# A change to a kernel

A Trainium2 kernel in raw Bass. Each change is traced through the code before it is run; then its result is given, and at the end why.

## The inputs

From the reference program:

~~~python
D_MODEL = 2048
BATCH = 1
SEQ = 256
DEPTH = 2
MIX_WIDTH = D_MODEL
EPS = 1e-6
LRU_WIDTH = MIX_WIDTH // 2
LRU_BLOCKS = 8
LRU_BLOCK_W = LRU_WIDTH // LRU_BLOCKS
CONV_W = 4
LRU_C = 8.0
MLSTM_WIDTH = MIX_WIDTH // 2
MLSTM_HEADS = 4
MLSTM_DV = MLSTM_WIDTH // MLSTM_HEADS
MLSTM_DK = MLSTM_DV // 2
MLSTM_QK = MLSTM_HEADS * MLSTM_DK
MLSTM_CHUNK = 128
AB_IN = 2 * LRU_WIDTH + 2 * MLSTM_QK + 2 * MLSTM_WIDTH + 2 * MLSTM_HEADS
SB_HEADS = 16
SB_HEAD_DIM = MIX_WIDTH // SB_HEADS
SB_BLOCK = 128
FFN_HIDDEN = ((8 * D_MODEL // 3 + 255) // 256) * 256
kernel_name = "hybrid_rglru_mlstm_stickbreaking_adaln"
_drawn_inputs = setup_inputs
def setup_inputs(seed: int = 0) -> dict:
    key = jax.random.key(seed)
    ks = jax.random.split(key, 24)
    f32 = jnp.float32
    ne, no = (DEPTH + 1) // 2, DEPTH // 2
    def nrm(k, shape, scale):
        return jax.random.normal(k, shape, f32) * scale
    u = jax.random.uniform(ks[13], (ne, LRU_WIDTH), f32, 0.9, 0.999)
    mlstm_gate_b = jnp.stack([nrm(ks[14], (ne, MLSTM_HEADS), 0.1),
                              jax.random.uniform(ks[15], (ne, MLSTM_HEADS), f32, 3.0, 6.0)], axis=1)
    return {
        "x": nrm(ks[0], (BATCH, SEQ, D_MODEL), 1.0),
        "c": nrm(ks[1], (BATCH, D_MODEL), 1.0),
        "ada_w": nrm(ks[2], (DEPTH, 2, D_MODEL, 3 * D_MODEL), 0.5 * D_MODEL ** -0.5),
        "ada_b": nrm(ks[3], (DEPTH, 2, 3 * D_MODEL), 0.02),
        "norm_g": 1.0 + nrm(ks[4], (DEPTH, 2, D_MODEL), 0.02),
        "final_g": 1.0 + nrm(ks[5], (D_MODEL,), 0.02),
        "ffn_w1": nrm(ks[6], (DEPTH, D_MODEL, FFN_HIDDEN), D_MODEL ** -0.5),
        "ffn_w3": nrm(ks[7], (DEPTH, D_MODEL, FFN_HIDDEN), D_MODEL ** -0.5),
        "ffn_w2": nrm(ks[8], (DEPTH, FFN_HIDDEN, D_MODEL), FFN_HIDDEN ** -0.5),
        "ab_w_in": nrm(ks[9], (ne, D_MODEL, AB_IN), D_MODEL ** -0.5),
        "ab_w_out": nrm(ks[10], (ne, MIX_WIDTH, D_MODEL), MIX_WIDTH ** -0.5),
        "lru_conv_w": nrm(ks[11], (ne, CONV_W, LRU_WIDTH), CONV_W ** -0.5),
        "lru_conv_b": nrm(ks[12], (ne, LRU_WIDTH), 0.02),
        "lru_gate_w": nrm(ks[16], (ne, 2, LRU_BLOCKS, LRU_BLOCK_W, LRU_BLOCK_W), LRU_BLOCK_W ** -0.5),
        "lru_gate_b": nrm(ks[17], (ne, 2, LRU_WIDTH), 0.02),
        "lru_lambda": jnp.log(u) - jnp.log1p(-u),
        "mlstm_gate_b": mlstm_gate_b,
        "mlstm_norm_g": 1.0 + nrm(ks[18], (ne, MLSTM_WIDTH), 0.02),
        "sb_w_qkv": nrm(ks[19], (no, D_MODEL, 3 * SB_HEADS * SB_HEAD_DIM), D_MODEL ** -0.5),
        "sb_w_out": nrm(ks[20], (no, SB_HEADS * SB_HEAD_DIM, D_MODEL), (SB_HEADS * SB_HEAD_DIM) ** -0.5),
    }
def setup_inputs(seed=0):
    import zlib
    import numpy as np
    out = dict(_drawn_inputs(seed))
    spreads = {}
    factors = {'norm_g': 4.498,
     'final_g': 7.544,
     'lru_conv_b': 8.0,
     'lru_gate_b': 8.0,
     'mlstm_norm_g': 27.36}
    for name, (base, spread) in spreads.items():
        noise = np.random.default_rng([zlib.crc32(name.encode()), seed]).standard_normal(out[name].shape)
        drawn = base * np.exp(spread * noise) if base else spread * noise
        out[name] = __import__('jax').numpy.asarray(drawn.astype(out[name].dtype))
    for name, factor in factors.items():
        out[name] = (out[name] * factor).astype(out[name].dtype)
    return out
~~~

## The kernel

This version passes the check below. Parts that the changes do not touch are left out, as marked.

~~~python
from contextlib import ExitStack
import concourse.bass as bass
from concourse import mybir
ALU = mybir.AluOpType
ACT = mybir.ActivationFunctionType
AX = mybir.AxisListType
F32 = mybir.dt.float32
F32R = mybir.dt.float32r
P = 128
T = 256
D = 2048
KT = D // P
FFN = 5632
FT = FFN // P
EPS = 1e-6
HM = 4
DK = 128
DV = 256
DH = 128
LT = 8
LRU_C = 8.0
GROUPS = [16, 16, 12]
CH = 4
HALF = D // 2
HK = KT // 2
NEVER = -1e30
CREDIT = 4
NORM_STEP = 7
SPLIT_STEP = 12
EARLY = 2 * KT
UP = [2 * n // CH for n in GROUPS]
DOWN = KT // CH
FFN_BODIES = sum(UP) + DOWN * len(GROUPS)
IN0 = 0
OUT0 = IN0 + 10
FFN0 = OUT0 + DOWN
IN1 = FFN0 + FFN_BODIES
OUT1 = IN1 + 12
FFN1 = OUT1 + DOWN
BODIES = FFN1 + FFN_BODIES
LAST_UPDATE = [None, OUT0, FFN0 + FFN_BODIES - DOWN, OUT1, BODIES - DOWN]
UPDATES = {"out0": 0, "down0": KT, "out1": KT * 4, "down1": KT * 5}
STORED = {"qk": (0, 4, 0, 4, 1.0), "o": (8, 4, 8, 4, 1.0), "x_branch": (16, 4, 16, 4, 1.0),
          "y_branch": (24, 4, 24, 4, 1.0), "q": (0, 0, 32, 8, float(DH) ** -0.5), "k": (4, 0, 36, 8, 1.0)}
TOKENS = ("v", "vs")
def run_stream(eng, body, between):
    def bodies(first, count, kind, pair=0, units=0, q=0, i0=0):
        with eng.Fori(0, count) as i:
            body(i + first, kind, q, i + i0, i * (units // 2) + pair, units)
    def ffn(first, layer):
        up, down = f"up{layer}", f"down{layer}"
        def group(q, pair, units):
            b = q * (UP[0] + DOWN) + first
            peel = 0 if q else 1
            if peel:
                body(b, up, q, 0, pair, units, True)
            with eng.Fori(peel, UP[0]) as i:
                body(b + i, up, q, i, i + pair, units)
            units = 0 if layer else units
            with eng.Fori(0, DOWN) as i:
                body(b + UP[0] + i, down, q, i, i + (pair + UP[0]), units)
# ... lines 62 to 120 left out
def split_lead(n, s):
    return n + (s + 2) // CH, (s + 2) % CH
def bass_trunk(nc, xT, c_row, wts, ada, ada_b, norm_g, wgate, conv, lru_w, lru_b, lam, gate_b, mnorm_g, out):
    with ExitStack() as ctx:
        def sb(name, shape, dt=F32):
            return ctx.enter_context(nc.sbuf_tensor(name, shape, dt))
        def sem(name):
            return ctx.enter_context(nc.semaphore(name))
        ps = ctx.enter_context(nc.psum_tensor("ps", [P, 8, 512], F32))
# ... lines 130 to 133 left out
        whigh = sb("whigh", [P, 4, HALF], F32R)
        wlow = sb("wlow", [P, 4, HALF], F32R)
        adaw = sb("adaw", [P, 2, D])
        cact = sb("cact", [P, D])
        work = sb("work", [P, 34, T])
# ... lines 139 to 148 left out
        tri = sb("tri", [P, P])
        shut = sb("shut", [P, 2, P])
        pick = sb("pick", [P, HM, HM])
        epsb = sb("epsb", [P, 1])
        convw = sb("convw", [P, LT, 5])
        lrub = sb("lrub", [P, 2, LT])
        lamb = sb("lamb", [P, LT])
        lamt = sb("lamt", [P, 4, LT])
        lruc = sb("lruc", [P, 2, LT])
        mng = sb("mng", [P, 8])
        gb = sb("gb", [HM, 2])
        gcol = sb("gcol", [P, 2, HM])
        weight_loaded = [sem(f"weight_loaded{s}") for s in range(CH)]
        ada_loaded = [sem(f"ada_loaded{s}") for s in range(2)]
        names = """c_loaded norm_consts_loaded x_loaded small_loaded lru_w_loaded stored
            high_ready low_ready halves_multiplied chunks_evicted half_added half_stored
            unit_done mod_added c_ready consts_ready pick_ready
            square_step variance_ready std_ready rstd_ready rstd_spread slope_ready scaled_ready
            hn_high_ready hn_ready final_ready
            silu_ready hidden_product hidden_high hidden_ready
            gate_w_high gate_w_ready lam_abs lam_exp lam_ready
            gates_summed gate_halves gate_rows forget_abs forget_exp forget_log
            decay_rows gate_cols gate_cols_read m_scores_raw m_weights m_scored m_products m_floor_ready m_den_abs m_normed
            m_squared m_square_summed m_meansq m_roots m_rstd_rows m_rstd_spread o_ready m_gated m_out m_high
            conv_scaled conv_tap conv_ready lru_gates_ready lru_tanh lru_decay lru_a_ready lru_in_gated lru_root_in
            lru_roots lru_in lru_state gelu_ready lru_out lru_high mixer_low
                        s_scores s_abs s_exp1 s_log s_softplus s_masked s_logits s_probs
            s_out s_high s_low dve_chain pool_chain""".split()
        S = {n: sem(n) for n in names}
        QK, XC, X, Y = (work[:, i:i + 8, :] for i in (0, 8, 16, 24))
        GW = QK
        def flat(ap):
            return ap.rearrange("p a t -> p (a t)")
        def work_tile(i):
            return flat(work[:, bass.ds(i, 1), :])
        vtok = [flat(work[:, 16 + 4 * j:20 + 4 * j, :]) for j in range(2)]
# ... lines 185 to 188 left out
        def m_square_sum(h):
            return head2_squares[:, :] if h == 2 else work[:, 30 + h, :]
        s_vtok = flat(work[:, 12:16, :]).rearrange("p (j n) -> p j n", j=2)
        def s_soft(w):
            return flat(work[:, 16 + 3 * w:19 + 3 * w, :]).rearrange("p (h n) -> p h n", h=2)
        def s_tmp(w):
            return flat(work[:, 22 + 3 * w:25 + 3 * w, :]).rearrange("p (h n) -> p h n", h=2)
        def row(i):
            return work[0:HM, 9 + i if i < 6 else 26 + i, :]
# ... lines 198 to 203 left out
        def mod_vec(i, m=slice(0, KT)):
            return mod[:, i * KT:i * KT + KT][:, m]
        def units_count(v):
            return (v + 1) * KT
        def unit_place(u):
            slot = (u + 2) % 4
            if slot < 2:
                return adaw[:, slot, :], ada_loaded[slot], u // 4
            return raw[:, slot, :], weight_loaded[slot], u // 4
        EARLY_LOADS = EARLY // 4
        def weight_count(n, s):
            return (n + (EARLY_LOADS if s >= 2 else 0)) * 16 + 16
        block = ctx.enter_context(nc.Block())
        @block.sync
        def _(sp):
            sp.dma_start(cact[:, :], c_row.to_broadcast([P, D])).then_inc(S["c_loaded"], 16)
            sp.dma_start(mod[:, :], ada_b).then_inc(S["norm_consts_loaded"], 16)
            sp.dma_start(gains[:, :, :], norm_g).then_inc(S["norm_consts_loaded"], 16)
            def body(n, kind, q, i, pair, units, fresh=False, inner=None):
                for s in range(CH):
                    if units >= 0:
                        sp.wait_ge(S["low_ready"], n * 8 + 2 * s + 2)
                        sp.dma_start(raw[:, s, :], wts[bass.ds(n * CH + s + CH, 1), :, :].rearrange("a p n -> p (a n)"))\
                          .then_inc(weight_loaded[s], 16)
                    for u in range(s * units // CH, (s + 1) * units // CH):
                        sp.wait_ge(S["unit_done"], pair * 2 + u + 1)
                        sp.dma_start(adaw[:, u % 2, :], ada[bass.ds(pair * 2 + u, 1), :, :].rearrange("a p n -> p (a n)"))\
                          .then_inc(ada_loaded[u % 2], 16)
            def between(name, c):
                if name == "prologue":
                    for u in range(EARLY):
                        place, loaded, before = unit_place(u)
                        if before:
                            sp.wait_ge(S["unit_done"], u - 4 + 3)
                        sp.dma_start(place, ada[u, :, :]).then_inc(loaded, 16)
                        if u == 1:
                            sp.dma_start(x[:, :, :], xT).then_inc(S["x_loaded"], 16)
                        if u == 2 * SPLIT_STEP - 5:
                            for s in range(2):
                                sp.dma_start(raw[:, s, :], wts[s, :, :]).then_inc(weight_loaded[s], 16)
                    for s in range(2, CH):
                        sp.wait_ge(S["unit_done"], EARLY - 4 + (s - 2) + 3)
                        sp.dma_start(raw[:, s, :], wts[s, :, :]).then_inc(weight_loaded[s], 16)
                if name == "norm" and c == 4:
                    for j in range(4):
                        sp.wait_ge(S["final_ready"], 4 * j + 4)
                        sp.dma_start(out[:, 4 * j:4 * j + 4, :], x[:, 4 * j:4 * j + 4, :]).then_inc(S["stored"], 16)
                    sp.wait_ge(S["stored"], 64)
            run_stream(sp, body, between)
        @block.gpsimd
        def _(pool):
# ... lines 255 to 269 left out
            def squares(norm):
                if norm:
                    pool.wait_ge(S["variance_ready"], norm)
                    pool.wait_ge(S["chunks_evicted"], LAST_UPDATE[norm] * CH + 1 + CREDIT)
                else:
                    pool.wait_ge(S["x_loaded"], 16)
                pool.memset(squares_sum, 0.0).then_inc(S["square_step"], 1)
                def squared(m):
                    xm = x[:, bass.ds(m, 1), :].rearrange("p a t -> p (a t)")
                    if norm:
                        pool.wait_ge(S["chunks_evicted"], m + LAST_UPDATE[norm] * CH + 1 + CREDIT)
                    pool.wait_ge(S["square_step"], m * 2 + 32 * norm + 1)
                    pool.tensor_tensor(square, xm, xm, ALU.mult).then_inc(S["square_step"], 1)
                with pool.Fori(0, KT - 1) as m:
                    squared(m)
                    pool.wait_ge(S["square_step"], m * 2 + 32 * norm + 2)
                    pool.tensor_tensor(squares_sum, squares_sum, square, ALU.add).then_inc(S["square_step"], 1)
                squared(KT - 1)
            def between(name, c):
                if name == "norm":
                    squares(c)
                elif name == "scores":
                    for w in range(2):
                        pool.wait_ge(S["s_softplus"], c * 2 + w + 1)
                        for h in range(2):
                            for block in (slice(0, P), slice(T, T + P)):
                                m = s_soft(w)[:, h, block]
                                pool.affine_select(out=m, in_=m, compare_op=ALU.is_gt, fill=0.0, base=0,
                                                   pattern=[[1, P]], channel_multiplier=-1).then_inc(S["s_masked"], 1)
# ... lines 299 to 302 left out
                between("scores", g)
            between("norm", 3)
            between("norm", 4)
        @block.scalar
        def _(act):
            def split(n, s):
                act.wait_ge(weight_loaded[s], weight_count(n, s))
                for h in range(2):
                    act.wait_ge(S["halves_multiplied"], n * 8 + 2 * s + h + 1)
                    act.activation(whigh[:, (2 * s + h) % 4, :], raw[:, s, h * HALF:(h + 1) * HALF], ACT.Copy)\
                       .then_inc(S["high_ready"], 1)
            def body(n, kind, q, i, pair, units, fresh=False, inner=None):
                for s in range(CH):
                    if units >= 0 or s < 2:
                        split(*split_lead(n, s))
                    if kind in STORED:
                        first, tiles, number, numbers, factor = STORED[kind]
                        act.wait_ge(S["halves_multiplied"], n * 8 + 2 * s + 2 + CREDIT)
                        dst = work_tile(i * tiles + (first + s))
                        act.activation(dst, ps[:, s, T:2 * T], ACT.Copy, scale=factor)\
                           .then_inc(S["half_stored"], 1)
                    if kind[:2] == "up" and s % 2:
                        act.wait_ge(S["chunks_evicted"], n * CH + s + CREDIT)
                        act.activation(work[:, 2 + s // 2, :], work[:, s // 2, :], ACT.Silu).then_inc(S["silu_ready"], 1)
                    if s == 1 and inner:
                        between(*inner)
            def norm(i):
                act.wait_ge(S["consts_ready"], 5)
                act.activation(warm[:, :], epsb[:, :], ACT.Sqrt)
                act.wait_ge(S["variance_ready"], i + 1)
                act.activation(rstd[:, :], ps[:, 7, 0:2], ACT.Sqrt, scale=1.0 / D, bias=epsb[:, 0:1]).then_inc(S["std_ready"], 1)
                if i < 4:
                    for k in range(KT):
                        if i == 0 and k == 2 * (SPLIT_STEP - NORM_STEP):
                            split(0, 0)
                            split(0, 1)
                        act.wait_ge(S["scaled_ready"], KT * i + k + 1)
                        act.activation(hn[:, k, 0, :], work[:, k, :], ACT.Identity, bias=mod_vec(3 * i)[:, k:k + 1])\
                           .then_inc(S["hn_high_ready"], 1)
            def between(name, c):
                if name == "start":
                    act.wait_ge(S["c_loaded"], 16)
                    act.activation(cact[:, :], cact[:, :], ACT.Silu).then_inc(S["c_ready"], 1)
                    for dst, src in ((wg_raw[:, :, :], wgate), (convw[:, :, :], conv), (lrub[:, :, :], lru_b), (lamb[:, :], lam),
                                     (gb[:, :], gate_b), (mng[:, :], mnorm_g)):
                        act.dma_start(dst, src).then_inc(S["small_loaded"], 16)
                    act.wait_ge(S["small_loaded"], 16 * 6)
                    act.activation(wg[:, :, 0, :], wg_raw[:, :, :], ACT.Copy).then_inc(S["gate_w_high"], 1)
                    act.wait_ge(S["lam_abs"], 1)
                    act.activation(lamt[:, 1, :], lamt[:, 0, :], ACT.Exp, scale=-1.0).then_inc(S["lam_exp"], 1)
                elif name == "norm" and c:
                    norm(c)
                elif name == "prologue":
                    norm(0)
                elif name == "gate_rows":
                    act.wait_ge(S["forget_abs"], 1)
                    act.activation(row(2), row(1), ACT.Exp, scale=-1.0).then_inc(S["forget_exp"], 1)
                    act.wait_ge(S["forget_exp"], 1)
                    act.activation(row(2), row(2), ACT.Ln, bias=ones[0:HM, 0:1]).then_inc(S["forget_log"], 1)
# ... lines 362 to 380 left out
                elif name == "mlstm_out":
                    act.wait_ge(S["chunks_evicted"], (IN0 + 6) * CH + CREDIT)
                    act.activation(flat(XC), flat(XC), ACT.Tanh, scale=0.5).then_inc(S["o_ready"], 1)
                    act.wait_ge(S["m_gated"], 2)
                    act.dma_start(flat(GW), lru_w).then_inc(S["lru_w_loaded"], 16)
                    for j in range(0, 8, 4):
                        act.wait_ge(S["m_out"], j + 4)
                        act.activation(mid[:, j:j + 4, 0, :], XC[:, j:j + 4, :], ACT.Copy).then_inc(S["m_high"], 1)
                elif name == "conv":
                    act.wait_ge(S["mixer_low"], 2)
                    act.wait_ge(S["chunks_evicted"], (IN0 + 8) * CH + CREDIT)
                    for n in range(LT):
                        act.activation(XC[:, n, :], X[:, n, :], ACT.Identity, scale=convw[:, n, 3:4],
# ... lines 394 to 416 left out
                elif name == "lru_out":
                    y = flat(Y[:, 4 * c:4 * c + 4, :])
                    act.wait_ge(S["chunks_evicted"], (IN0 + 9 + c) * CH + CREDIT)
                    act.activation(y, y, ACT.Gelu_apprx_tanh).then_inc(S["gelu_ready"], 1)
                    for n in range(4 * c, 4 * c + 4):
                        act.wait_ge(S["lru_out"], n + 1)
                        act.activation(mid[:, 8 + n, 0, :], Y[:, n, :], ACT.Copy).then_inc(S["lru_high"], 1)
                elif name == "scores":
                    for w in range(2):
                        act.wait_ge(S["s_scores"], c * 2 + w + 1)
                        act.activation(s_tmp(w), ps[:, 4 + 2 * w:6 + 2 * w, 0:T + P], ACT.Abs).then_inc(S["s_abs"], 1)
                        act.wait_ge(S["s_abs"], c * 2 + w + 1)
                        act.activation(s_tmp(w), s_tmp(w), ACT.Exp, scale=-1.0).then_inc(S["s_exp1"], 1)
                        act.wait_ge(S["s_exp1"], c * 2 + w + 1)
                        act.activation(s_tmp(w), s_tmp(w), ACT.Ln, bias=ones[:, 0:1]).then_inc(S["s_log"], 1)
# ... lines 432 to 435 left out
                elif name == "values":
                    for w in range(2):
                        act.wait_ge(S["s_out"], c * 2 + w + 1)
                        act.activation(mid[:, bass.ds(c * 4 + 2 * w, 2), 0, :],
                                       ps[:, 4 + 2 * w, :].rearrange("p (h t) -> p h t", h=2), ACT.Copy).then_inc(S["s_high"], 1)
            run_stream(act, body, between)
        @block.vector
        def _(dve):
            links = [0]
            def link(ins):
                links[0] += 1
                ins.then_inc(S["dve_chain"], 1)
                dve.wait_ge(S["dve_chain"], links[0])
            def split(n, s):
                for h in range(2):
                    dve.wait_ge(S["high_ready"], n * 8 + 2 * s + h + 1)
                    half = (2 * s + h) % 4
                    dve.tensor_tensor(wlow[:, half, :], raw[:, s, h * HALF:(h + 1) * HALF], whigh[:, half, :].bitcast(F32),
                                      ALU.subtract).then_inc(S["low_ready"], 1)
            def add_unit(place, u, first):
                if u == 0 and first is not None:
                    dve.wait_ge(S["mod_added"], first)
                dve.tensor_tensor_reduce(out=place, in0=place, in1=cact[:, :], scale=1.0, scalar=0.0, op0=ALU.mult,
                                         op1=ALU.add, accum_out=dots[:, u:u + 1]).then_inc(S["unit_done"], 1)
            def add_to_mod(first, units):
                dve.wait_ge(S["unit_done"], first + units + 2)
                columns = mod[:, bass.ds(first, units)]
                dve.tensor_tensor(columns, columns, dots[:, 0:units], ALU.add).then_inc(S["mod_added"], units)
            def units_of(pair, units, s):
                for u in range(s * units // CH, (s + 1) * units // CH):
                    dve.wait_ge(ada_loaded[u % 2], (pair + (u // 2 - EARLY // 2 + EARLY_LOADS)) * 16 + 16)
                    add_unit(adaw[:, u % 2, :], u, pair * 2)
            def halves_sum(s):
                return ps[:, s, :].rearrange("p (h t) -> p t h", h=2)
            def sum_halves(dst, s):
                dve.tensor_reduce(dst, halves_sum(s), AX.X, ALU.add).then_inc(S["chunks_evicted"], 1)
            def update_x(n, s, kind, q, i):
                norm = {"out0": 0, "down0": 1, "out1": 2, "down1": 3}[kind]
                count = q * KT + i * CH + UPDATES[kind] + s
                m = bass.ds(i * CH + s, 1)
                gate = mod[:, bass.ds(i * CH + (s + (3 * norm + 2) * KT), 1)]
                dve.wait_ge(S["mod_added"], units_count(3 * norm + 2))
                tmp = work[:, 8 + s, :]
                xm = x[:, m, :].rearrange("p a t -> p (a t)")
                dve.scalar_tensor_tensor(tmp, ps[:, s, 0:T], gate, xm, ALU.mult, ALU.add).then_inc(S["half_added"], 1)
                dve.wait_ge(S["half_added"], count + 1)
                dve.scalar_tensor_tensor(xm, ps[:, s, T:2 * T], gate, tmp, ALU.mult, ALU.add).then_inc(S["chunks_evicted"], 1)
            def body(n, kind, q, i, pair, units, fresh=False, inner=None):
                for s in range(CH):
                    update_first = s == CH - 1 and kind[:3] in ("out", "dow")
                    if not update_first and (units >= 0 or s < 2):
                        split(*split_lead(n, s))
                    dve.wait_ge(S["halves_multiplied"], n * 8 + 2 * s + 2 + CREDIT)
                    if kind in STORED:
                        first, tiles, number, numbers, factor = STORED[kind]
                        dst = work_tile(i * tiles + (first + s))
                        dve.wait_ge(S["half_stored"], i * numbers + (number + s + 1))
                        dve.scalar_tensor_tensor(dst, ps[:, s, 0:T], factor, dst, ALU.mult, ALU.add).then_inc(S["chunks_evicted"], 1)
                    elif kind in TOKENS:
                        if s < 2:
                            dve.wait_ge(S["chunks_evicted"], n * CH + s + CREDIT)
                            dve.sem_inc(S["chunks_evicted"], 1)
                        elif s == 3:
                            for j in range(2):
                                dst = s_vtok[:, j, :] if kind == "vs" else vtok[j][:, bass.ds(i * 512, 512)]
                                dve.tensor_copy(dst, ps[:, 2 + j, :]).then_inc(S["chunks_evicted"], 1)
                    elif kind[:2] == "up":
                        j = s // 2
                        if s % 2 == 0:
                            sum_halves(work[:, j, :], s)
                            units_of(pair, units, s)
                        else:
                            layer = int(kind[2])
                            tile = i * 2 + j
                            count = q * GROUPS[0] + i * 2 + (layer * FT + j)
                            sum_halves(work[:, 4 + j, :], s)
                            units_of(pair, units, s)
                            dve.wait_ge(S["silu_ready"], count + 1)
                            dve.wait_ge(S["chunks_evicted"], n * CH + s + 1 + CREDIT)
                            dve.tensor_tensor(work[:, 6 + j, :], work[:, 2 + j, :], work[:, 4 + j, :], ALU.mult)\
                               .then_inc(S["hidden_product"], 1)
                            dve.wait_ge(S["hidden_product"], count + 1)
                            high = mid[:, bass.ds(tile, 1), 0, :].rearrange("p a t -> p (a t)")
                            low = mid[:, bass.ds(tile, 1), 1, :].rearrange("p a t -> p (a t)")
                            dve.tensor_copy(high, work[:, 6 + j, :]).then_inc(S["hidden_high"], 1)
                            dve.wait_ge(S["hidden_high"], count + 1)
                            dve.tensor_tensor(low, work[:, 6 + j, :], high.bitcast(F32), ALU.subtract).then_inc(S["hidden_ready"], 1)
                    else:
                        update_x(n, s, kind.replace("short", ""), q, i)
                        if update_first and units >= 0:
                            split(*split_lead(n, s))
                    if kind[:2] != "up":
                        units_of(pair, units, s)
                    if s == 1 and inner:
                        between(*inner)
                if units > 0:
                    add_to_mod(pair * 2, units)
            def mixer_constants():
# ... lines 534 to 552 left out
                dve.tensor_scalar(lruc[:, 0, :], t, LRU_C / 2, None, ALU.mult)
                dve.tensor_scalar(lruc[:, 1, :], t, -LRU_C / 2, None, ALU.mult).then_inc(S["lam_ready"], 1)
            def rstd_of(i):
                dve.wait_ge(S["std_ready"], i + 1)
                dve.reciprocal(rstd[:, :], rstd[:, :]).then_inc(S["rstd_ready"], 1)
                dve.wait_ge(S["rstd_spread"], i + 1)
            def scaled(i, k):
                dve.scalar_tensor_tensor(work[:, k, :], x[:, k, :], slope[:, k:k + 1], rstd_row, ALU.mult, ALU.mult)\
                   .then_inc(S["scaled_ready"], 1)
            def low(i, k):
                dve.wait_ge(S["hn_high_ready"], KT * i + k + 1)
                dve.scalar_tensor_tensor(hn[:, k, 1, :], work[:, k, :], mod_vec(3 * i)[:, k:k + 1],
                                         hn[:, k, 0, :].bitcast(F32), ALU.add, ALU.subtract).then_inc(S["hn_ready"], 1)
            def norm(i):
                if i < 4:
                    dve.wait_ge(S["mod_added"], units_count(3 * i + 1))
                    dve.scalar_tensor_tensor(slope[:, :], mod_vec(3 * i + 1), 1.0, gains[:, i, :], ALU.add, ALU.mult)\
                       .then_inc(S["slope_ready"], 1)
                rstd_of(i)
                if i == 4:
                    for k in range(KT):
                        dve.scalar_tensor_tensor(x[:, k, :], x[:, k, :], gains[:, 4, k:k + 1], rstd_row,
                                                 ALU.mult, ALU.mult).then_inc(S["final_ready"], 1)
                    return
                dve.wait_ge(S["slope_ready"], i + KT)
                for k in range(KT):
                    scaled(i, k)
                    if k:
                        low(i, k - 1)
                low(i, KT - 1)
            def between(name, c):
                if name == "start":
                    dve.sem_inc(S["unit_done"], 2)
                    dve.sem_inc(S["chunks_evicted"], CREDIT)
# ... lines 587 to 589 left out
                elif name == "prologue":
                    normed = 0
                    for k in range(KT):
# ... lines 593 to 602 left out
                        dve.wait_ge(S["unit_done"], 2 * k + 2 + 2)
                        dve.tensor_tensor(columns, columns, dots[:, u % 4 - 1:u % 4 + 1], ALU.add).then_inc(S["mod_added"], 2)
                        dve.wait_ge(S["mod_added"], 2 * k + 2)
                        dve.scalar_tensor_tensor(slope[:, k:k + 1], mod_vec(1)[:, k:k + 1], 1.0, gains[:, 0, k:k + 1],
                                                 ALU.add, ALU.mult).then_inc(S["slope_ready"], 1)
                        if k == NORM_STEP:
                            rstd_of(0)
# ... lines 610 to 668 left out
                    def low_part(j):
                        dve.wait_ge(S["m_high"], j // 4 + 1)
                        dve.tensor_tensor(mid[:, j:j + 4, 1, :], XC[:, j:j + 4, :], mid[:, j:j + 4, 0, :].bitcast(F32), ALU.subtract)\
                           .then_inc(S["mixer_low"], 1)
# ... lines 673 to 680 left out
                elif name == "conv":
                    for back in (1, 2, 3):
                        for n in range(LT):
# ... lines 684 to 687 left out
                            dve.scalar_tensor_tensor(XC[:, n, back:T], X[:, n, 0:T - back], convw[:, n, 3 - back:4 - back],
                                                     XC[:, n, back:T], ALU.mult, ALU.add)\
                               .then_inc(S["conv_ready" if back == 3 else "conv_tap"], 1)
                elif name == "lru":
                    half = range(4 * c, 4 * c + 4)
# ... lines 693 to 718 left out
                elif name == "scores":
                    for w in range(2):
                        z = ps[:, 4 + 2 * w:6 + 2 * w, 0:T + P]
                        dve.wait_ge(S["s_log"], c * 2 + w + 1)
                        dve.scalar_tensor_tensor(s_soft(w), z, 0.0, s_tmp(w), ALU.max, ALU.add).then_inc(S["s_softplus"], 1)
                elif name == "values":
                    for w in range(2):
# ... lines 726 to 731 left out
        def _(pe):
            def fresh_half(n, kind):
                src = mid if kind[:3] == "out" else hn
                norm = {"qk": 0, "up0": 1, "q": 2, "up1": 3}.get(kind)
                pe.wait_ge(S["chunks_evicted"], n * CH + 2)
                pe.wait_ge(S["low_ready"], n * 8 + 4)
                for kk in range(KT):
                    if kind == "out0":
                        pe.wait_ge(S["mixer_low"], kk // 4 + 1 if kk < 8 else kk - 8 + 3)
                    elif kind == "out1":
                        pe.wait_ge(S["s_low"], kk // 2 + 1 + 2)
                    else:
                        pe.wait_ge(S["hn_ready"], KT * norm + kk + 1)
                    w = slice(kk % HK * P, kk % HK * P + P)
                    for s in range(2):
                        half = 2 * s + kk // HK
                        pe.matmul(ps[:, s, :], whigh[:, half, w], src[:, kk, :, :], start=kk == 0, stop=False,
                                  skip_group_check=True)
                        ins = pe.matmul(ps[:, s, T:2 * T], wlow[:, half, w], src[:, kk, 0, :], start=False,
                                        stop=kk == KT - 1, skip_group_check=True)
                        if kk % HK == HK - 1 and (s == 0 or kk == KT - 1):
                            ins.then_inc(S["halves_multiplied"], s + 1)
            def tokens_body(n, kind):
                for s in range(CH):
                    for h in range(2):
                        pe.wait_ge(S["low_ready"], n * 8 + 2 * s + h + 1)
                        half = (2 * s + h) % 4
                        for j in range(2):
                            tok = slice(j * P, j * P + P)
                            if s == 0 and h == 0:
                                pe.wait_ge(S["chunks_evicted"], n * CH + 3 + j)
                            for k in range(2):
                                kk = 4 * s + 2 * h + k
                                w = slice(k * 512, k * 512 + 512)
                                for first, a, b in ((kk == 0, 0, whigh), (False, 0, wlow), (False, 1, whigh)):
                                    ins = pe.matmul(ps[:, 2 + j, :], hn[:, kk, a, tok], b[:, half, w], start=first,
                                                    stop=kk == KT - 1 and a == 1, skip_group_check=True)
                        ins.then_inc(S["halves_multiplied"], 1)
            def body(n, kind, q, i, pair, units, fresh=False, inner=None):
                if kind in TOKENS:
                    return tokens_body(n, kind)
                if fresh:
                    fresh_half(n, kind)
                src = mid if kind[:3] in ("out", "dow") else hn
                kts = GROUPS[2] if "short" in kind else KT
                for s in range(2 if fresh else 0, CH):
                    pe.wait_ge(S["chunks_evicted"], n * CH + s + 1)
                    for h in range(2):
                        pe.wait_ge(S["low_ready"], n * 8 + 2 * s + h + 1)
                        half = (2 * s + h) % 4
                        for k in range(min(HK, kts - h * HK)):
                            kk = h * HK + k
                            if kind[:4] == "down":
                                if kk >= kts - 4 or kk % 4 == 0:
                                    first = q * GROUPS[0] + int(kind[4]) * FT
                                    pe.wait_ge(S["hidden_ready"], first + (kk + 1 if kk >= kts - 4 else kk + 4))
                            w = slice(k * P, k * P + P)
                            pe.matmul(ps[:, s, :], whigh[:, half, w], src[:, kk, :, :], start=kk == 0, stop=False,
                                      skip_group_check=True)
                            ins = pe.matmul(ps[:, s, T:2 * T], wlow[:, half, w], src[:, kk, 0, :], start=False,
                                            stop=kk == kts - 1, skip_group_check=True)
                        ins.then_inc(S["halves_multiplied"], 1)
                    if s == 1 and inner:
                        between(*inner)
            def head_row(h):
                return ident[0:HM, h:h + 1].to_broadcast([HM, P])
            def between(name, c):
                if name == "start":
                    pe.sem_inc(S["halves_multiplied"], CREDIT)
                elif name == "norm":
                    for last, squares in enumerate((squares_sum, square)):
                        pe.wait_ge(S["square_step"], 32 * c + 31 + last)
                        for j in range(2):
                            ins = pe.matmul(ps[:, 7, j:j + 1], squares[:, j * P:j * P + P], ones[:, 0:1], start=last + j == 0,
                                            stop=last == 1, skip_group_check=True)
                    ins.then_inc(S["variance_ready"], 1)
                    pe.wait_ge(S["rstd_ready"], c + 1)
                    for j in range(2):
                        ins = pe.matmul(rstd_row[:, j * P:j * P + P], rstd[:, j:j + 1].to_broadcast([P, P]), ident[:, :],
                                        start=True, stop=True)
                    ins.then_inc(S["rstd_spread"], 1)
                elif name == "gate_sums":
                    pe.wait_ge(S["gate_w_ready"], 1)
                    for k in range(KT):
                        pe.matmul(ps[0:2 * HM, 4, :], wg[:, k, 0, :], hn[:, k, :, :], start=k == 0, stop=False,
                                  skip_group_check=True)
                        ins = pe.matmul(ps[0:2 * HM, 4, T:2 * T], wg[:, k, 1, :], hn[:, k, 0, :], start=False,
                                        stop=k == KT - 1, skip_group_check=True)
                    ins.then_inc(S["gates_summed"], 1)
                elif name == "gate_rows":
                    pe.wait_ge(S["gate_halves"], 1)
                    for which in range(2):
                        ins = pe.matmul(ps[0:HM, 4, which * T:which * T + T], ident[0:2 * HM, HM * which:HM * which + HM], gate_sum,
                                        start=True, stop=True)
                    ins.then_inc(S["gate_rows"], 1)
                elif name == "head":
                    def causal(dst, lhs):
                        pe.matmul(dst, lhs[0], m_score[:, 0:T], start=True, stop=False, skip_group_check=True)
                        return pe.matmul(dst[:, P:T], lhs[1], m_score[:, T:T + P], start=False, stop=True, skip_group_check=True)
                    if c == 0:
                        pe.wait_ge(S["decay_rows"], 1)
                        for j in range(2):
                            ins = pe.matmul(ps[:, 6, HM * j:HM * j + HM], row(5)[:, j * P:j * P + P], ident[0:HM, 0:HM],
                                            start=True, stop=True)
                        ins.then_inc(S["gate_cols"], 1)
                        pe.wait_ge(S["chunks_evicted"], (IN0 + 2) * CH + CREDIT)
                    if c:
                        h = c - 1
                        pe.wait_ge(S["m_scored"], h + 1)
                        pe.wait_ge(S["chunks_evicted"], (IN0 + 3 + h // 2) * CH + CREDIT)
                        if h:
                            pe.wait_ge(S["m_normed"], h)
                        pe.matmul(ps[:, 6, 0:T], head_row(h), row(7), start=True, stop=True, skip_group_check=True)
                        causal(ps[:, 6, T:2 * T], [ones[:, :]] * 2)
                        for v in range(2):
                            col = h * DV + v * P
                            ins = causal(ps[:, 7, v * T:v * T + T], [t[:, col:col + P] for t in vtok])
                        ins.then_inc(S["m_products"], 1)
                    if c < HM:
                        h = c
# ... lines 852 to 858 left out
                elif name == "head_roots":
# ... lines 860 to 864 left out
                    for v in range(2):
                        ins = pe.matmul(ps[0:HM, 4, 0:T], pick[:, 3, :], m_square[:, v, :], start=False, stop=v == 1,
                                        skip_group_check=True)
                    ins.then_inc(S["m_meansq"], 1)
                elif name == "mlstm_out":
                    pe.wait_ge(S["m_rstd_rows"], 1)
                    for h in range(HM):
                        ins = pe.matmul(ps[:, 4 + h // 2, h % 2 * T:h % 2 * T + T], head_row(h), row(6), start=True, stop=True)
                    ins.then_inc(S["m_rstd_spread"], 1)
                elif name == "lru":
                    pe.wait_ge(S["lru_w_loaded"], 16)
# ... lines 876 to 884 left out
                elif name == "scores":
                    pe.wait_ge(S["chunks_evicted"], (c * 3 + (IN1 + 2)) * CH + CREDIT)
                    pe.wait_ge(S["s_low"], c * 2 + 2)
                    for w in range(2):
                        for h in (2 * w, 2 * w + 1):
                            q, k = work[:, h, :], work[:, 4 + h, :]
                            pe.matmul(ps[:, 4 + h, 0:T], k[:, 0:P], q, start=True, stop=False, skip_group_check=True)
                            ins = pe.matmul(ps[:, 4 + h, T:T + P], k[:, P:T], q[:, P:T], start=False, stop=False,
                                            skip_group_check=True)
                        ins.then_inc(S["s_scores"], 1)
                elif name == "sums":
                    for w in range(2):
                        pe.wait_ge(S["s_masked"], (c * 2 + w) * 4 + 4)
                        for h in range(2):
# ... lines 899 to 903 left out
                            for block in (slice(0, P), slice(T, T + P)):
                                ins = pe.matmul(z[:, block], ident[:, :], shut[:, 1, :], start=False, stop=True, skip_group_check=True)
                        ins.then_inc(S["s_logits"], 1)
                elif name == "values":
                    pe.wait_ge(S["chunks_evicted"], (c * 3 + (IN1 + 3)) * CH + CREDIT)
# ... lines 909 to 919 left out
def kernel(x, c, ada_w, ada_b, norm_g, final_g, ffn_w1, ffn_w3, ffn_w2, ab_w_in, ab_w_out, lru_conv_w, lru_conv_b,
# ... lines 921 to 924 left out
    def chunks(w):
        k, n = w.shape
        return w.reshape(k // P, P, n // P, P).transpose(2, 1, 0, 3).reshape(n // P, P, k)
# ... lines 928 to 931 left out
    def put(c):
        wts[at[0]:at[0] + c.shape[0], :, :c.shape[2]] = c
        at[0] += c.shape[0]
    def put_ffn(layer):
        first = 0
        for n in GROUPS:
            cols = slice(first * P, (first + n) * P)
            put(np.stack([chunks(w1[layer][:, cols]), chunks(w3[layer][:, cols])], axis=1).reshape(2 * n, P, D))
            put(chunks(w2[layer][cols]))
            first += n
    def token_chunks(w):
        k, n = w.shape
        return w.reshape(k // 512, 4, P, n // 512, 512).transpose(3, 0, 2, 1, 4).reshape(n * k // (P * D), P, D)
# ... lines 945 to 957 left out
    def cols(a, lead):
        a = np.asarray(a).reshape(lead, -1, P)
        return np.ascontiguousarray(a.transpose(2, 0, 1))
# ... lines 961 to 978 left out
    args = {name: nc.dram_tensor(name + "_dram", a.shape, mybir.dt.from_np(a.dtype), kind="ExternalInput").ap()
            for name, a in data.items()}
    out = nc.dram_tensor("out_dram", (P, KT, T), F32, kind="ExternalOutput").ap()
# ... lines 982 to 985 left out
~~~

## The check

Each version is built for the chip and then run in the instruction-level simulator with its race detector on. The run must end, and the outputs must be finite and agree with the reference within bounds. A version can fail by a data race, a semaphore race, a deadlock, NaN or inf, wrong values, a read of memory that it has not written, or a refusal by the build. The simulator fills memory that was never written with NaN and refuses most reads of bytes that still belong to an earlier tile.

## Change 1, to the kernel above

~~~diff
--- before.py
+++ after.py
@@ -39,7 +39,6 @@
 FFN1 = OUT1 + DOWN
 BODIES = FFN1 + FFN_BODIES
 LAST_UPDATE = [None, OUT0, FFN0 + FFN_BODIES - DOWN, OUT1, BODIES - DOWN]
-UPDATES = {"out0": 0, "down0": KT, "out1": KT * 4, "down1": KT * 5}
 STORED = {"qk": (0, 4, 0, 4, 1.0), "o": (8, 4, 8, 4, 1.0), "x_branch": (16, 4, 16, 4, 1.0),
           "y_branch": (24, 4, 24, 4, 1.0), "q": (0, 0, 32, 8, float(DH) ** -0.5), "k": (4, 0, 36, 8, 1.0)}
 TOKENS = ("v", "vs")
@@ -161,11 +160,11 @@
         weight_loaded = [sem(f"weight_loaded{s}") for s in range(CH)]
         ada_loaded = [sem(f"ada_loaded{s}") for s in range(2)]
         names = """c_loaded norm_consts_loaded x_loaded small_loaded lru_w_loaded stored
-            high_ready low_ready halves_multiplied chunks_evicted half_added half_stored
+            high_ready low_ready halves_multiplied chunks_evicted
             unit_done mod_added c_ready consts_ready pick_ready
             square_step variance_ready std_ready rstd_ready rstd_spread slope_ready scaled_ready
             hn_high_ready hn_ready final_ready
-            silu_ready hidden_product hidden_high hidden_ready
+            hidden_high hidden_ready
             gate_w_high gate_w_ready lam_abs lam_exp lam_ready
             gates_summed gate_halves gate_rows forget_abs forget_exp forget_log
             decay_rows gate_cols gate_cols_read m_scores_raw m_weights m_scored m_products m_floor_ready m_den_abs m_normed
@@ -319,11 +318,11 @@
                         first, tiles, number, numbers, factor = STORED[kind]
                         act.wait_ge(S["halves_multiplied"], n * 8 + 2 * s + 2 + CREDIT)
                         dst = work_tile(i * tiles + (first + s))
-                        act.activation(dst, ps[:, s, T:2 * T], ACT.Copy, scale=factor)\
-                           .then_inc(S["half_stored"], 1)
-                    if kind[:2] == "up" and s % 2:
+                        act.activation(dst, ps[:, s, 0:T], ACT.Copy, scale=factor).then_inc(S["chunks_evicted"], 1)
+                    if kind[:2] == "up" and s % 2 == 0:
+                        act.wait_ge(S["halves_multiplied"], n * 8 + 2 * s + 2 + CREDIT)
                         act.wait_ge(S["chunks_evicted"], n * CH + s + CREDIT)
-                        act.activation(work[:, 2 + s // 2, :], work[:, s // 2, :], ACT.Silu).then_inc(S["silu_ready"], 1)
+                        act.activation(work[:, 2 + s // 2, :], ps[:, s, 0:T], ACT.Silu).then_inc(S["chunks_evicted"], 1)
                     if s == 1 and inner:
                         between(*inner)
             def norm(i):
@@ -465,32 +464,22 @@
                 for u in range(s * units // CH, (s + 1) * units // CH):
                     dve.wait_ge(ada_loaded[u % 2], (pair + (u // 2 - EARLY // 2 + EARLY_LOADS)) * 16 + 16)
                     add_unit(adaw[:, u % 2, :], u, pair * 2)
-            def halves_sum(s):
-                return ps[:, s, :].rearrange("p (h t) -> p t h", h=2)
-            def sum_halves(dst, s):
-                dve.tensor_reduce(dst, halves_sum(s), AX.X, ALU.add).then_inc(S["chunks_evicted"], 1)
             def update_x(n, s, kind, q, i):
                 norm = {"out0": 0, "down0": 1, "out1": 2, "down1": 3}[kind]
-                count = q * KT + i * CH + UPDATES[kind] + s
                 m = bass.ds(i * CH + s, 1)
                 gate = mod[:, bass.ds(i * CH + (s + (3 * norm + 2) * KT), 1)]
                 dve.wait_ge(S["mod_added"], units_count(3 * norm + 2))
-                tmp = work[:, 8 + s, :]
                 xm = x[:, m, :].rearrange("p a t -> p (a t)")
-                dve.scalar_tensor_tensor(tmp, ps[:, s, 0:T], gate, xm, ALU.mult, ALU.add).then_inc(S["half_added"], 1)
-                dve.wait_ge(S["half_added"], count + 1)
-                dve.scalar_tensor_tensor(xm, ps[:, s, T:2 * T], gate, tmp, ALU.mult, ALU.add).then_inc(S["chunks_evicted"], 1)
+                dve.scalar_tensor_tensor(xm, ps[:, s, 0:T], gate, xm, ALU.mult, ALU.add).then_inc(S["chunks_evicted"], 1)
             def body(n, kind, q, i, pair, units, fresh=False, inner=None):
                 for s in range(CH):
                     update_first = s == CH - 1 and kind[:3] in ("out", "dow")
                     if not update_first and (units >= 0 or s < 2):
                         split(*split_lead(n, s))
-                    dve.wait_ge(S["halves_multiplied"], n * 8 + 2 * s + 2 + CREDIT)
+                    if kind not in STORED and not (kind[:2] == "up" and s % 2 == 0):
+                        dve.wait_ge(S["halves_multiplied"], n * 8 + 2 * s + 2 + CREDIT)
                     if kind in STORED:
-                        first, tiles, number, numbers, factor = STORED[kind]
-                        dst = work_tile(i * tiles + (first + s))
-                        dve.wait_ge(S["half_stored"], i * numbers + (number + s + 1))
-                        dve.scalar_tensor_tensor(dst, ps[:, s, 0:T], factor, dst, ALU.mult, ALU.add).then_inc(S["chunks_evicted"], 1)
+                        pass
                     elif kind in TOKENS:
                         if s < 2:
                             dve.wait_ge(S["chunks_evicted"], n * CH + s + CREDIT)
@@ -501,20 +490,15 @@
                                 dve.tensor_copy(dst, ps[:, 2 + j, :]).then_inc(S["chunks_evicted"], 1)
                     elif kind[:2] == "up":
                         j = s // 2
-                        if s % 2 == 0:
-                            sum_halves(work[:, j, :], s)
-                            units_of(pair, units, s)
-                        else:
+                        units_of(pair, units, s)
+                        if s % 2:
                             layer = int(kind[2])
                             tile = i * 2 + j
                             count = q * GROUPS[0] + i * 2 + (layer * FT + j)
-                            sum_halves(work[:, 4 + j, :], s)
-                            units_of(pair, units, s)
-                            dve.wait_ge(S["silu_ready"], count + 1)
+                            dve.wait_ge(S["chunks_evicted"], n * CH + s + CREDIT)
+                            dve.tensor_tensor(work[:, 6 + j, :], work[:, 2 + j, :], ps[:, s, 0:T], ALU.mult)\
+                               .then_inc(S["chunks_evicted"], 1)
                             dve.wait_ge(S["chunks_evicted"], n * CH + s + 1 + CREDIT)
-                            dve.tensor_tensor(work[:, 6 + j, :], work[:, 2 + j, :], work[:, 4 + j, :], ALU.mult)\
-                               .then_inc(S["hidden_product"], 1)
-                            dve.wait_ge(S["hidden_product"], count + 1)
                             high = mid[:, bass.ds(tile, 1), 0, :].rearrange("p a t -> p (a t)")
                             low = mid[:, bass.ds(tile, 1), 1, :].rearrange("p a t -> p (a t)")
                             dve.tensor_copy(high, work[:, 6 + j, :]).then_inc(S["hidden_high"], 1)
@@ -745,10 +729,9 @@
                     w = slice(kk % HK * P, kk % HK * P + P)
                     for s in range(2):
                         half = 2 * s + kk // HK
-                        pe.matmul(ps[:, s, :], whigh[:, half, w], src[:, kk, :, :], start=kk == 0, stop=False,
-                                  skip_group_check=True)
-                        ins = pe.matmul(ps[:, s, T:2 * T], wlow[:, half, w], src[:, kk, 0, :], start=False,
-                                        stop=kk == KT - 1, skip_group_check=True)
+                        for last, a, part in ((False, 0, whigh), (False, 1, whigh), (True, 0, wlow)):
+                            ins = pe.matmul(ps[:, s, 0:T], part[:, half, w], src[:, kk, a, :], start=kk == 0 and part is whigh and a == 0,
+                                            stop=last and kk == KT - 1)
                         if kk % HK == HK - 1 and (s == 0 or kk == KT - 1):
                             ins.then_inc(S["halves_multiplied"], s + 1)
             def tokens_body(n, kind):
@@ -786,10 +769,9 @@
                                     first = q * GROUPS[0] + int(kind[4]) * FT
                                     pe.wait_ge(S["hidden_ready"], first + (kk + 1 if kk >= kts - 4 else kk + 4))
                             w = slice(k * P, k * P + P)
-                            pe.matmul(ps[:, s, :], whigh[:, half, w], src[:, kk, :, :], start=kk == 0, stop=False,
-                                      skip_group_check=True)
-                            ins = pe.matmul(ps[:, s, T:2 * T], wlow[:, half, w], src[:, kk, 0, :], start=False,
-                                            stop=kk == kts - 1, skip_group_check=True)
+                            for last, a, part in ((False, 0, whigh), (False, 1, whigh), (True, 0, wlow)):
+                                ins = pe.matmul(ps[:, s, 0:T], part[:, half, w], src[:, kk, a, :],
+                                                start=kk == 0 and part is whigh and a == 0, stop=last and kk == kts - 1)
                         ins.then_inc(S["halves_multiplied"], 1)
                     if s == 1 and inner:
                         between(*inner)
~~~

### Trace

1. The diff, in order.
- Constants: `UPDATES` goes.
- Semaphores: `half_added`, `half_stored`, `silu_ready`, `hidden_product` go.
- Scalar `body`, STORED: it reads `ps[:, s, 0:T]`, writes the work tile, and increments `chunks_evicted`.
- Scalar `body`, up, even s: Silu reads PSUM bank s, writes `work[:, 2 + s // 2, :]`, and increments `chunks_evicted`.
- Vector: `sum_halves` goes. `update_x` is one instruction. STORED becomes `pass`, and the `halves_multiplied` wait is skipped for STORED and even up chunks.
- Vector, up, odd s: the product reads bank s and increments `chunks_evicted`.
- Tensor, `fresh_half` and `body`: three matmuls of 256 columns into `ps[:, s, 0:T]`, replacing one of 512 and one of 256.

2. Removed names. `half_added`, `half_stored`, `silu_ready` and `hidden_product` were used only in the printed lines that go; no printed line that stays uses them or `UPDATES`. `between` is partly left out, so unseen uses cannot be excluded.

3. The new matmuls. For kk = 0 the first triple is (False, 0, whigh), so `start` is true once per bank. The second has a = 1 and the third uses `wlow`, so both accumulate. They sum high·high, high·low and low·high in columns 0 to 255: the same three products that previously stood in two halves. Does the interleaving of s = 0 and s = 1 in `fresh_half` clear another group? The Trainium skill's PSUM page says that a first matmul clears the written bits of its own 2 KiB bank; banks 0 and 1 differ. `stop` falls on the `wlow` matmul of kk = KT − 1 (or kts − 1), and the increment hangs on that same `ins`. With kts = 12, h = 1 runs kk 8 to 11 and stops at 11. This closes.

4. `update_x`: one scalar_tensor_tensor with a single PSUM input, the [P,1] gate and x in SBUF. Output equals in1 element for element. With the low part already in columns 0 to 255, the value is the old one. Legal for the engine.

5. Up chunks, order of increments. Take body n, with base B = n·4 + 4. Scalar at s = 0 waits `chunks_evicted` ≥ B and `halves_multiplied` ≥ 8n + 2 + 4, then Silu makes B + 1. Vector at s = 1 waits B + 1 and its matmul, and the product makes B + 2. Scalar at s = 2 waits B + 2 and makes B + 3. Vector at s = 3 waits B + 3 and makes B + 4. The next body's Scalar waits B + 4. Can Vector's wait for its own product (`n * CH + s + 1 + CREDIT`) be met by Silu of s = 2? That Silu waits for B + 2 itself. So two engines alternate here, each increment ordered behind the last. The write of `work[:, 2 + j, :]` is likewise behind the previous body's product. No deadlock: PE's s = 2 needs only previous-body evictions (4n + 3) and low_ready, while splits run two chunks ahead.

6. STORED after STORED: Scalar alone increments, in its own order. Do the splits lose a guard now that Vector skips `halves_multiplied`? `wlow` is written after `high_ready`, and Scalar raises that only after waiting `halves_multiplied` for the same half slot. Closed.

7. Body order at IN0, from the thresholds `(IN0 + 2)`, `(IN0 + 3 + h // 2)`, `(IN0 + 6)`, `(IN0 + 8)`, `(IN0 + 9 + c)`: qk 0–1, v 2–3, o 4–5, x_branch 6–7, y_branch 8–9. Those of `run_stream` are partly left out, but these counts fit.

8. qk to v: Vector in v at s = 0 waits `chunks_evicted` ≥ 2·4 + 0 + 4 = 12, all eight Scalar evictions plus the credit. It then increments to 13, and s = 1 makes 14. Ordered.

9. v to o, the reverse handover. Last v body n = 3: s = 0 and 1 make 17 and 18 through `dve.sem_inc`. At s = 3 Vector runs `split(*split_lead(3, 3))` = split(4, 1), waits `halves_multiplied` ≥ 24 + 8 + 4 = 36, then the two `dve.tensor_copy(dst, ps[:, 2 + j, :])` make 19 and 20. Next is body 4, kind o, whose evictions are Scalar's: `act.activation(dst, ps[:, s, 0:T], ACT.Copy, scale=factor).then_inc(S["chunks_evicted"], 1)`. Does anything hold the first one behind Vector's two copies?
- Scalar waits `halves_multiplied` ≥ 32 + 2 + 4 = 38 and never `chunks_evicted` on this path.
- Its split(4, 2) before that waits `weight_loaded[2]`, issued by SP after `low_ready` of (3, 2), produced by Vector in body 3 at s = 0; and `halves_multiplied` 32 + 4 + h + 1 = 37 and 38. Neither needs the copies.
- PE's body 4, s = 0, waits `chunks_evicted` ≥ 4·4 + 0 + 1 = 17, already made by the first `sem_inc`, and `low_ready` ≥ 33 and 34, made by split(4, 0) at s = 2 of body 3. Neither needs the copies.
So PE fills bank 0 for body 4, and Scalar evicts it, with no dependency on Vector's copies of banks 2 and 3.

10. What this does to a waiter. PE at body 4, s = 2, has `pe.wait_ge(S["chunks_evicted"], n * CH + s + 1)` = 19. It means that the copy of bank 2 is finished. From 18, as far as the printed lines show, the value 19 can now come either from Vector's first copy or from Scalar's increment for o, s = 0. With the second, and Scalar's s = 1 likewise able to give 20, PE may write bank 2 while `tensor_copy` still reads it. The Trainium skill's overview says that engines run in parallel and synchronise only through semaphores, so nothing else supplies the order. Would PE's other waits restore it? At s = 2, `low_ready` ≥ 37 comes from split(4, 2), which Vector runs in body 4, s = 0, after issuing both copies. Its start follows their issue, but that skill's VectorE page measured that back-to-back operations without a semaphore can leave the earlier one's tail unseen. More to the point, as far as the printed lines show, the counting wait itself is still satisfiable by different increments.

11. Previously every eviction increment came from Vector's one queue, and the STORED eviction followed the token copies there. Moving it to Scalar removed that queue order and put no wait in its place.

12. Other handovers. vs to the next q in layer 1 has the same shape, up to three more times. y_branch to out0: PE's `fresh_half` or `body` for out0 depends on `mixer_low`, behind Gelu's wait for `(IN0 + 9 + c) * CH`, so Scalar's y evictions are complete before Vector increments in out0. down to up: Scalar waits B first. up to down: Vector makes the last up increment and the next ones. All ordered.

13. Ranking. Arithmetic, operands and progress hold. The fault is structural on every schedule: at v to o, Scalar and Vector raise one counter unordered while PE waits on exact values. The PSUM overwrite of bank 2 is its possible consequence, needing late copies; the copies will normally finish well before a whole chunk of matmuls, so values would probably stay right. The forecast is therefore a semaphore race, with a data race on the token banks as second choice.

Verdict before the run: it fails with a semaphore race (chance of passing: 12 in 100).

### Result

The version failed with a semaphore race.

~~~text
SemaphoreRace: PE (I-12595) waits for semaphore $115 chunks_evicted >= 207, which can be met by DVE (I-6057) (incremented it to 207) and also by Activation (I-3129) (incremented it to 209): on hardware the wait may pass after either.
~~~

## Trying a fix

Steps 9 to 12 found this. The message shows it at vs (n = 50) to q (n = 51): PE's s = 2 wait is 51·4 + 3 = 207, DVE's bank 2 copy makes 207, Activation's first eviction makes 209. Scalar's STORED eviction must first wait for all earlier evictions.

~~~diff
--- before.py
+++ after.py
@@ -319,4 +319,5 @@
                         act.wait_ge(S["halves_multiplied"], n * 8 + 2 * s + 2 + CREDIT)
                         dst = work_tile(i * tiles + (first + s))
+                        act.wait_ge(S["chunks_evicted"], n * CH + s + CREDIT)
                         act.activation(dst, ps[:, s, 0:T], ACT.Copy, scale=factor).then_inc(S["chunks_evicted"], 1)
                     if kind[:2] == "up" and s % 2 == 0:
~~~

At q, n = 51, s = 0, Scalar now waits for 208, both token copies included, so its 209 comes after every increment that PE's wait counted; v to o waits for 20 likewise. No deadlock shows: Vector issues those copies at s = 3 of the earlier body and needs nothing from Scalar's later eviction. The remaining risk is a left-out line that relied on the Vector waits the change removed, which weighs less than the closed fault. Chance of passing: 77 in 100.

The patched version passed the check.

The patched version was not run on a chip. The patch cures the fault: each STORED eviction follows every earlier increment of `chunks_evicted`. Scalar's first eviction after a vs body gives up its overlap with Vector's copies. For s above 0 the wait repeats Scalar's own order, so by the rule a wait at s = 0 alone would give the same order; that form was not run.

## Why change 1 failed

The rule is the message's own: a counting wait may pass after any increments that reach its value. A later increment is safe if it is ordered after the wait or after the increments that the wait counted; Scalar's eviction was ordered after neither. Before change 1 Vector made both increments, in queue order.

Chip harm is unclear, not run. PE also waits for `low_ready` 413, raised on Vector's strict FIFO queue (the Trainium skill) behind both copies, which probably protects bank 2. PE's "values" wait for 208 could likewise be met without the copies if it stands after body 51's second chunk in PE's order; its place, and whether another wait covers it, are in left-out lines.

The trace in hindsight. Steps 9 to 11 decided it, but at v to o, which is not the site that the message names. Step 12's "vs to the next q in layer 1 has the same shape, up to three more times" names it: entering bodies 51, 54 and 57. Step 13's "structural on every schedule: at v to o" and step 9's "no dependency on Vector's copies" are wrong for v to o: the calls placed between those bodies by `run_stream` are left out, and there Scalar waits for `m_normed`, which Vector raises behind its copies. The patched version puts the wait at both handovers.

Step 10's "PE may write bank 2 while `tensor_copy` still reads it" is too strong: `low_ready` 37 comes after both copies on a FIFO queue, and the skill's stale-tail measurement concerns written data read by the next Vector instruction, not PSUM reads. That body 50 is vs and body 51 is q is read from the printed thresholds and fits the message's values; the lines of `run_stream` that place them are left out.

To carry over. When an eviction moves to another engine but keeps raising the same counter, check at each handover between instruction kinds that every increment of the new engine which a wait does not count is ordered after that wait, or after the increments that the wait counts. Putting the new engine's first increment behind the old engine's last, as the patch does, is one sufficient way.
